# A change to a kernel

A Trainium2 kernel in Tile for eight cores. Each change is traced through the code before it is run; then its result is given, and at the end why.

## The inputs

From the reference program:

~~~python
D_MODEL = 1024
BATCH = 1
SEQ = 1024
DEPTH = 1
ATTN_HEADS = 8
ATTN_HEAD_DIM = 64
ATTN_V_DIM = 2 * ATTN_HEAD_DIM
ATTN_WIDTH = ATTN_HEADS * 2 * ATTN_HEAD_DIM
Q_BLOCK = 128
CONV_WIDTH = 512
CONV_K = 3
POOL_WINDOWS = (2, 4, 8, 16)
POOL_GROUP = 128
POOL_WIDTH = POOL_GROUP * len(POOL_WINDOWS)
N_BRANCH = 3
D_FF = -(-8 * D_MODEL // (3 * 256)) * 256
EPS = 1e-6
OFF_Q = 0
OFF_K = OFF_Q + ATTN_WIDTH
OFF_V = OFF_K + ATTN_WIDTH
OFF_CB = OFF_V + ATTN_WIDTH
OFF_CC = OFF_CB + CONV_WIDTH
OFF_CH = OFF_CC + CONV_WIDTH
OFF_POOL = OFF_CH + CONV_WIDTH
OFF_GATE = OFF_POOL + POOL_WIDTH
IN_COLS = OFF_GATE + N_BRANCH * D_MODEL
kernel_name = "hybrid_diffattn_conv_pool_gated"
_drawn_inputs = setup_float32
def setup_float32(seed: int = 0) -> dict:
    key = jax.random.key(0)
    ks = jax.random.split(key, 24)
    f32 = jnp.float32
    nrm = lambda k, shape, fan_in: jax.random.normal(k, shape, f32) * fan_in ** -0.5
    gain = lambda k, shape: 1.0 + 0.02 * jax.random.normal(k, shape, f32)
    L, D = DEPTH, D_MODEL
    return {
        "x": jax.random.normal(ks[0], (BATCH, SEQ, D), f32),
        "g_pre_mix": gain(ks[1], (L, D)),
        "w_in": nrm(ks[2], (L, D, IN_COLS), D),
        "b_gate": 0.02 * jax.random.normal(ks[3], (L, N_BRANCH * D), f32),
        "lambda_q1": 0.1 * jax.random.normal(ks[4], (L, ATTN_HEAD_DIM), f32),
        "lambda_k1": 0.1 * jax.random.normal(ks[5], (L, ATTN_HEAD_DIM), f32),
        "lambda_q2": 0.1 * jax.random.normal(ks[6], (L, ATTN_HEAD_DIM), f32),
        "lambda_k2": 0.1 * jax.random.normal(ks[7], (L, ATTN_HEAD_DIM), f32),
        "subln_g": gain(ks[8], (L, ATTN_V_DIM)),
        "w_attn_proj": nrm(ks[9], (L, ATTN_WIDTH, D), ATTN_WIDTH),
        "conv_w": nrm(ks[10], (L, CONV_K, CONV_WIDTH), CONV_K),
        "w_conv_proj": nrm(ks[11], (L, CONV_WIDTH, D), CONV_WIDTH),
        "pool_w": nrm(ks[12], (L, len(POOL_WINDOWS), POOL_GROUP, POOL_GROUP), POOL_GROUP),
        "pool_scale": 1.0 + 0.1 * jax.random.normal(ks[13], (L, POOL_WIDTH), f32),
        "w_pool_proj": nrm(ks[14], (L, POOL_WIDTH, D), POOL_WIDTH),
        "w_out": nrm(ks[15], (L, D, D), D),
        "g_post_mix": gain(ks[16], (L, D)),
        "g_pre_ffn": gain(ks[17], (L, D)),
        "w_gate_up": nrm(ks[18], (L, D, 2 * D_FF), D),
        "w_down": nrm(ks[19], (L, D_FF, D), D_FF),
        "g_post_ffn": gain(ks[20], (L, D)),
    }
def setup_float32(seed=0):
    import zlib
    import numpy as np
    out = dict(_drawn_inputs(seed))
    spreads = {}
    factors = {'b_gate': 8.0,
     'lambda_k1': 4.161,
     'lambda_q2': 4.429,
     'subln_g': 6.254,
     'g_post_mix': 3.472,
     'g_pre_ffn': 3.462,
     'g_post_ffn': 18.538,
     'pool_scale': 2.692}
    for name, (base, spread) in spreads.items():
        noise = np.random.default_rng([zlib.crc32(name.encode()), seed]).standard_normal(out[name].shape)
        drawn = base * np.exp(spread * noise) if base else spread * noise
        out[name] = __import__('jax').numpy.asarray(drawn.astype(out[name].dtype))
    for name, factor in factors.items():
        out[name] = (out[name] * factor).astype(out[name].dtype)
    return out
def setup_inputs():
    return {k: jnp.asarray(v).astype(jnp.bfloat16) for k, v in setup_float32(0).items()}
~~~

## The kernel

This version passes the check below.

~~~python
import numpy as np
from concourse import mybir
import concourse.bass as bass
BF = mybir.dt.bfloat16
F32 = mybir.dt.float32
AF = mybir.ActivationFunctionType
ALU = mybir.AluOpType
AX = mybir.AxisListType
ET = mybir.EngineType
G8 = [list(range(8))]
EPS = 1e-6
NEG = -30000.0
OFF_Q, OFF_K, OFF_V = 0, 1024, 2048
OFF_CB, OFF_CC, OFF_CH, OFF_POOL, OFF_GATE = 3072, 3584, 4096, 4608, 5120
DFF = 2816
KB = 1024
PIECES = ((0, 512), (512, 256), (768, 256))
def input_shard_spec():
    return {}
def _bands():
    bf = mybir.dt.np(BF)
    t = np.zeros((8, 128, 8, 128), np.float64)
    a = np.arange(128)
    dist = a[None, :] - a[:, None]
    for r in range(8):
        w = 2 ** (r // 2 + 1)
        t[r, :, 0] = dist == 1
        t[r, :, 1] = dist == 2
        t[r, :, 2] = dist + 128 == 1
        t[r, :, 3] = dist + 128 == 2
        t[r, :, 4] = ((dist >= 0) & (dist < w)) / w - (dist == 0)
        t[r, :, 5] = (dist + 128 < w) / w
        first = ((dist >= 0) & (dist < w)) / np.minimum(a + 1, w)[None, :] - (dist == 0)
        t[r, :, 6] = first.astype(bf).astype(np.float64)
        t[r, :, 7] = first - t[r, :, 6]
    return t.astype(bf)
def kernel(tc, ins, outs):
    nc = tc.nc
    out = outs[0]
    sync, act, dve, pool, pe = nc.sync, nc.scalar, nc.vector, nc.gpsimd, nc.tensor
    btab = nc.inline_tensor(_bands(), name="band_table")
    w_in = ins["w_in"][0]
    x_in = ins["x"][0]
    pid = sync.partition_id()
    with (
        tc.sbuf_pool(name="big", bufs=1) as big,
        tc.sbuf_pool(name="mix", bufs=1) as mix,
        tc.sbuf_pool(name="con", bufs=1) as con,
        tc.sbuf_pool(name="tmp", bufs=2) as tmp,
        tc.psum_pool(name="ps", bufs=1) as psp,
        tc.manual_schedule(),
    ):
        def bt(shape, dt, name, off):
            return big.tile(shape, dt, name=name, offset=off)
        def mt(shape, dt, name, off, **kw):
            return mix.tile(shape, dt, name=name, offset=off, **kw)
        def ps1(shape=(128, 512), dt=F32):
            return psp.tile(list(shape), dt, name="b1", tag="b1", bufs=4)
        def ps2():
            return psp.tile([128, 1024], F32, name="b2", tag="b2", bufs=2)
        xsh = [bt([128, 4, 1024], BF, f"xs{h}", 8 * h * KB) for h in range(2)]
        xs = lambda i: xsh[i // 4][:, i % 4, :]
        xT = bt([128, 8, 1024], BF, "xT", 16 * KB)
        wi = bt([128, 8, 1024], BF, "wi", 32 * KB)
        wap = bt([128, 8, 1024], BF, "wap", 48 * KB)
        wcp = bt([128, 4, 1024], BF, "wcp", 64 * KB)
        wpp = bt([128, 4, 1024], BF, "wpp", 72 * KB)
        wo = bt([128, 8, 1024], BF, "wo", 80 * KB)
        guf = [bt([128, 8, 2, 512], BF, f"gu{b}", (96 + 16 * b) * KB) for b in range(3)]
        T = 144
        def ld_x(i):
            sync.dma_start(out=xs(i), in_=x_in[i * 128:(i + 1) * 128, :])
        def ld_w(dst0, n, src0, mul):
            sync.dma_start(
                out=wi[:, :, dst0:dst0 + n],
                in_=w_in[:, bass.ds(pid * mul + src0, n)].rearrange("(k p) n -> p k n", p=128),
            )
        rows = con.tile([32, 128], BF, name="rows")
        R_GPRE, R_GFFN, R_PSC, R_BG, R_SUB, R_LAM = 0, 8, 16, 20, 23, 24
        pool.memset(rows[:], 0.0)
        ident = con.tile([128, 128], BF, name="ident")
        maskn = con.tile([128, 128], BF, name="maskn")
        pool.memset(ident[:], 0.0)
        pool.affine_select(out=ident[:], in_=ident[:], compare_op=ALU.not_equal, fill=1.0,
                           base=0, pattern=[[-1, 128]], channel_multiplier=1)
        ones = con.tile([128, 128], F32, name="ones")
        pool.memset(ones[:], 1.0)
        pool.memset(maskn[:], 0.0)
        pool.affine_select(out=maskn[:], in_=maskn[:], compare_op=ALU.is_ge, fill=NEG,
                           base=0, pattern=[[-1, 128]], channel_multiplier=1)
        mhalf = con.tile([128, 1], F32, name="mhalf")
        pool.memset(mhalf[:], -0.5)
        def row(r, src, n=1, w=128):
            sync.dma_start(out=rows[r:r + n, 0:w], in_=src)
        vec = lambda nm: ins[nm][0].rearrange("(c p) -> c p", p=128)
        ld_x(0)
        row(R_GPRE, vec("g_pre_mix"), 8)
        for i in range(1, 4):
            ld_x(i)
        ld_w(0, 128, OFF_Q, 128)
        ld_w(128, 128, OFF_K, 128)
        row(R_SUB, ins["subln_g"][0:1, :])
        row(R_BG, ins["b_gate"][0][bass.ds(pid * 384, 384)].rearrange("(c p) -> c p", p=128), 3)
        ld_w(256, 128, OFF_V, 128)
        row(R_LAM, ins["lambda_q1"][0:1, :], 1, 64)
        row(R_LAM + 1, ins["lambda_k1"][0:1, :], 1, 64)
        ld_x(4)
        row(R_LAM + 2, ins["lambda_q2"][0:1, :], 1, 64)
        row(R_LAM + 3, ins["lambda_k2"][0:1, :], 1, 64)
        ld_x(5)
        row(R_PSC, vec("pool_scale"), 4)
        row(R_GFFN, vec("g_pre_ffn"), 8)
        ld_x(6)
        ld_x(7)
        ld_w(384, 64, OFF_CB, 64)
        ld_w(448, 64, OFF_POOL, 64)
        ld_w(512, 64, OFF_CC, 64)
        ld_w(576, 64, OFF_CH, 64)
        cwb = con.tile([128, 3, 64], BF, name="cwb")
        sync.dma_start(out=cwb[:], in_=ins["conv_w"][0:1, :, bass.ds(pid * 64, 64)].to_broadcast([128, 3, 64]))
        ld_w(640, 384, OFF_GATE, 384)
        bands = mt([128, 8, 128], BF, "bands", 23 * KB)
        sync.dma_start(out=bands[:], in_=btab[bass.ds(pid, 1), :, :, :].rearrange("o p a b -> (o p) a b"))
        xown = con.tile([128, 1024], BF, name="xown")
        gpm = con.tile([128, 1024], BF, name="gpm")
        gpf = con.tile([128, 1024], BF, name="gpf")
        poolw = mt([128, 4, 128], BF, "poolw", 25 * KB)
        sync.dma_start(out=xown[:], in_=x_in[bass.ds(pid * 128, 128), :])
        sync.dma_start(out=poolw[:], in_=ins["pool_w"][0].rearrange("g c d -> c g d"))
        sync.dma_start(out=wcp[:], in_=ins["w_conv_proj"][0].rearrange("(k p) n -> p k n", p=128))
        sync.dma_start(out=wpp[:], in_=ins["w_pool_proj"][0].rearrange("(k p) n -> p k n", p=128))
        for nm_, t_ in (("w_attn_proj", wap), ("w_out", wo)):
            for hf_ in range(2):
                sync.dma_start(out=t_[:, hf_ * 4:(hf_ + 1) * 4, :],
                               in_=ins[nm_][0][hf_ * 512:(hf_ + 1) * 512, :].rearrange("(k p) n -> p k n", p=128))
        sync.dma_start(out=gpm[:], in_=ins["g_post_mix"][0:1, :].to_broadcast([128, 1024]))
        sync.dma_start(out=gpf[:], in_=ins["g_post_ffn"][0:1, :].to_broadcast([128, 1024]))
        wgu = ins["w_gate_up"][0]
        def ld_gu(t, b):
            n = min(512, DFF - b * 512)
            for u in range(2):
                sync.dma_start(out=t[:, :, u, :n],
                               in_=wgu[:, u * DFF + b * 512:u * DFF + b * 512 + n].rearrange("(k p) n -> p k n", p=128))
        for b in range(2):
            ld_gu(guf[b], b)
        def rstd_of(dst, ss):
            pool.tensor_scalar(out=dst, in0=ss, scalar1=EPS, scalar2=None, op0=ALU.add)
            pool.tensor_tensor(out=dst, in0=dst, in1=mhalf[:].to_broadcast(list(dst.shape)), op=ALU.pow)
        cols = con.tile([128, 32], F32, name="cols")
        gpre = cols[:, R_GPRE:R_GPRE + 8]
        gffn = cols[:, R_GFFN:R_GFFN + 8]
        psc = cols[:, R_PSC:R_PSC + 4]
        bgh = con.tile([128, 3], F32, name="bgh")
        subs = con.tile([128, 1], F32, name="subs")
        nlam = con.tile([128, 1], F32, name="nlam")
        gprec = con.tile([128, 8], F32, name="gprec")
        def small_g():
            p = psp.tile([128, 2048], BF, name="b2", tag="b2", bufs=2)
            pe.transpose(p[:, 0:8], rows[0:8, :], ident[0:8, 0:8])
            dve.tensor_copy(out=gprec[:], in_=p[:, 0:8])
        lp = con.tile([64, 2], F32, name="lp")
        def small_rest():
            p = ps1((128, 32), BF)
            pe.transpose(p[:], rows[:], ident[0:32, 0:32])
            dve.tensor_copy(out=cols[:], in_=p[:])
            for j in range(2):
                pool.tensor_tensor(out=lp[:, j:j + 1], in0=cols[0:64, R_LAM + 2 * j:R_LAM + 2 * j + 1],
                                   in1=cols[0:64, R_LAM + 2 * j + 1:R_LAM + 2 * j + 2], op=ALU.mult)
        def small_lam():
            p = ps1((128, 2))
            pe.matmul(p[:], ones[0:64, :], lp[:], start=True, stop=True)
            lexp = con.tile([128, 2], F32, name="lexp")
            act.activation(out=lexp[:], in_=p[:], func=AF.Exp)
            dve.scalar_tensor_tensor(out=nlam[:], in0=lexp[:, 1:2], scalar=-0.2, in1=lexp[:, 0:1], op0=ALU.add, op1=ALU.subtract)
            dve.tensor_scalar(out=subs[:], in0=cols[:, R_SUB:R_SUB + 1], scalar1=0.8, scalar2=None, op0=ALU.mult)
            dve.tensor_scalar(out=bgh[:], in0=cols[:, R_BG:R_BG + 3], scalar1=0.5, scalar2=None, op0=ALU.mult)
        xss = con.tile([128, 8], F32, name="xss")
        xr = con.tile([128, 8], F32, name="xr")
        Rb = bt([128, 512], F32, "Rb", 4 * KB)
        dg = bt([128, 4, 128], F32, "dg", 6 * KB)
        def junk_of(eng, w=1024):
            n = "ja" if eng is act else "jd"
            return tmp.tile([128, 1024], BF, name=n, tag=n, bufs=1)[:, :w]
        def sq(i, eng):
            junk = junk_of(eng)
            if eng is act:
                act.activation(out=junk, in_=xs(i), func=AF.Square, scale=1.0 / 32, accum_out=xss[:, i:i + 1])
            else:
                dve.scalar_tensor_tensor(out=junk, in0=xs(i), scalar=1.0 / 1024, in1=xs(i),
                                         op0=ALU.mult, op1=ALU.mult, accum_out=xss[:, i:i + 1])
        def rs4(h):
            s = slice(4 * h, 4 * h + 4)
            rstd_of(xr[:, s], xss[:, s])
        def xfirst():
            pts = [ps1((128, 1024), BF) for _ in range(4)]
            for i in range(4):
                for c in range(8):
                    pe.transpose(pts[c // 2][:, (c % 2) * 512 + i * 128:(c % 2) * 512 + (i + 1) * 128], xs(i)[:, c * 128:(c + 1) * 128], ident[:])
                sq(i, dve if i % 2 else act)
            rs4(0)
            for c in (0, 4, 1, 5, 2, 6, 3, 7):
                src = pts[c // 2][:, (c % 2) * 512:(c % 2) * 512 + 512]
                if c < 4:
                    dve.tensor_scalar(out=xT[:, c, 0:512], in0=src, scalar1=gprec[:, c:c + 1], scalar2=None, op0=ALU.mult)
                else:
                    act.activation(out=xT[:, c, 0:512], in_=src, func=AF.Copy, scale=gprec[:, c:c + 1])
        def rmm():
            for i in range(4):
                dve.tensor_scalar(out=dg[:, i, :], in0=ident[:], scalar1=xr[:, i:i + 1], scalar2=None, op0=ALU.mult)
            p = ps1()
            for i in range(4):
                pe.matmul(p[:, i * 128:(i + 1) * 128], ones[:], dg[:, i, :], start=True, stop=True)
            act.copy(out=Rb[:], in_=p[:])
        def xnorm1():
            sq(7, dve)
            rs4(1)
        def xscale1():
            for i in range(4, 8):
                dve.tensor_scalar(out=xs(i), in0=xs(i), scalar1=xr[:, i:i + 1], scalar2=None, op0=ALU.mult)
        def xtrans1(c0, c1):
            for c in range(c0, c1):
                pt = ps1((128, 512), BF)
                for j in range(4):
                    pe.transpose(pt[:, j * 128:(j + 1) * 128], xsh[1][:, j, c * 128:(c + 1) * 128], ident[:])
                d = xT[:, c, 512:1024]
                if c % 2:
                    dve.tensor_scalar(out=d, in0=pt[:], scalar1=gprec[:, c:c + 1], scalar2=None, op0=ALU.mult)
                else:
                    act.activation(out=d, in_=pt[:], func=AF.Copy, scale=gprec[:, c:c + 1])
        qT = bt([128, 1024], BF, "qT", (T + 0) * KB)
        kT = bt([128, 1024], BF, "kT", (T + 2) * KB)
        V = bt([128, 8, 128], BF, "V", (T + 4) * KB)
        def proj_T(col, h):
            p = ps1()
            for n, k in enumerate((0, 4, 1, 5, 2, 6, 3, 7)):
                pe.matmul(p[:], wi[:, k, col:col + 128], xT[:, k, h * 512:(h + 1) * 512], start=(n == 0), stop=(n == 7))
            return p
        def qk(h, col, dst):
            p = proj_T(col, h)
            d = dst[:, h * 512:(h + 1) * 512]
            if h == 0:
                return lambda: dve.scalar_tensor_tensor(out=d, in0=p[:], scalar=1.0 if col else 0.125, in1=Rb[:], op0=ALU.mult, op1=ALU.mult)
            if col:
                dve.tensor_copy(out=d, in_=p[:])
            else:
                act.activation(out=d, in_=p[:], func=AF.Copy, scale=0.125)
        def v_(h):
            p = ps1()
            for j in range(4):
                s = 4 * h + j
                for k in range(8):
                    pe.matmul(p[:, j * 128:(j + 1) * 128], xT[:, k, s * 128:(s + 1) * 128], wi[:, k, 256:384],
                              start=(k == 0), stop=(k == 7))
            if h:
                act.copy(out=V[:, 4:8, :], in_=p[:].rearrange("p (a b) -> p a b", a=4))
            else:
                for j in range(4):
                    act.activation(out=V[:, j, :], in_=p[:, j * 128:(j + 1) * 128], func=AF.Copy, scale=xr[:, j:j + 1])
        GP = bt([128, 8, 128], BF, "GP", 0)
        Uc = bt([128, 8, 64], F32, "Uc", 2 * KB)
        UW = bt([128, 3, 8, 64], BF, "UW", 8 * KB)
        cps = bt([128, 8, 128], BF, "cps", 11 * KB)
        def cp(h, b):
            p = ps1()
            for j in range(2):
                s = 4 * h + 2 * b + j
                for k in range(8):
                    pe.matmul(p[:, j * 256:(j + 1) * 256], xT[:, k, s * 128:(s + 1) * 128], wi[:, k, 384:640],
                              start=(k == 0), stop=(k == 7))
            hc = tmp.tile([128, 2, 64], F32, name="hc")
            s0 = 4 * h + 2 * b
            pv = p[:].rearrange("p (a b) -> p a b", a=2)
            if h:
                act.copy(out=GP[:, s0:s0 + 2, :], in_=pv[:, :, 0:128])
                act.copy(out=hc[:], in_=pv[:, :, 192:256])
                dve.tensor_tensor(out=Uc[:, s0:s0 + 2, :], in0=pv[:, :, 128:192], in1=hc[:], op=ALU.mult)
            else:
                for j in range(2):
                    r = xr[:, s0 + j:s0 + j + 1]
                    act.activation(out=GP[:, s0 + j, :], in_=pv[:, j, 0:128], func=AF.Copy, scale=r)
                    act.activation(out=hc[:, j, :], in_=pv[:, j, 192:256], func=AF.Copy, scale=r)
                for j in range(2):
                    r = xr[:, s0 + j:s0 + j + 1]
                    dve.scalar_tensor_tensor(out=Uc[:, s0 + j, :], in0=pv[:, j, 128:192], scalar=r, in1=hc[:, j, :],
                                             op0=ALU.mult, op1=ALU.mult)
        def taps():
            for j in range(3):
                pool.tensor_tensor(out=UW[:, j], in0=Uc[:], in1=cwb[:, j:j + 1, :].to_broadcast([128, 8, 64]), op=ALU.mult)
        def convpool():
            f = lambda t: t.rearrange("p a b -> p (a b)")
            p = ps1()
            pe.matmul(p[:], ident[:], f(UW[:, 2]), start=True, stop=False)
            pe.matmul(p[:], bands[:, 0, :], f(UW[:, 1]), start=False, stop=False)
            pe.matmul(p[:], bands[:, 1, :], f(UW[:, 0]), start=False, stop=False)
            pe.matmul(p[:, 64:], bands[:, 2, :], f(UW[:, 1, 0:7]), start=False, stop=False)
            pe.matmul(p[:, 64:], bands[:, 3, :], f(UW[:, 0, 0:7]), start=False, stop=True)
            dve.tensor_tensor(out=cps[:, :, 0:64], in0=p[:].rearrange("p (a b) -> p a b", a=8), in1=GP[:, :, 0:64], op=ALU.mult)
            p = ps1()
            pe.matmul(p[:, 0:64], bands[:, 6, :], GP[:, 0, 64:128], start=True, stop=False)
            pe.matmul(p[:, 0:64], bands[:, 7, :], GP[:, 0, 64:128], start=False, stop=True)
            p3 = p[:].rearrange("p (a b) -> p a b", a=8)
            pe.matmul(p3[:, 1:8, :], bands[:, 4, :], GP[:, 1:8, 64:128], start=True, stop=False)
            pe.matmul(p3[:, 1:8, :], bands[:, 5, :], GP[:, 0:7, 64:128], start=False, stop=True)
            act.copy(out=cps[:, :, 64:128], in_=p3)
        ats = bt([128, 8, 128], BF, "ats", (T + 14) * KB)
        atr = mt([128, 8, 128], BF, "atr", 13 * KB)
        cpr = mt([128, 2, 512], BF, "cpr", 15 * KB)
        gts = mt([128, 3, 8, 128], BF, "gts", 0)
        gtr = mt([128, 24, 128], BF, "gtr", 17 * KB)
        def gate(h, g):
            p = proj_T(640 + g * 128, h)
            t = tmp.tile([128, 512], F32, name="gt", tag="f32s", bufs=2)
            if h == 0:
                dve.tensor_tensor(out=t[:], in0=p[:], in1=Rb[:], op=ALU.mult)
            act.activation(out=t[:], in_=p[:] if h else t[:], func=AF.Tanh, scale=0.5, bias=bgh[:, g:g + 1])
            dve.tensor_scalar(out=gts[:, g, 4 * h:4 * h + 4, :].rearrange("p a b -> p (a b)"), in0=t[:],
                              scalar1=0.5, scalar2=0.5, op0=ALU.mult, op1=ALU.add)
        st_ = {}
        def S(i):
            W = (i + 1) * 128
            if i < 4:
                s = ps2()
                sc = [s[:, 0:W], s[:, 512:512 + W]]
            else:
                sc = [ps2()[:, 0:W] for _ in range(2)]
            for c in range(2):
                for n0 in range(0, W, 512):
                    n = min(512, W - n0)
                    pe.matmul(sc[c][:, n0:n0 + n], qT[c * 64:(c + 1) * 64, i * 128:W], kT[c * 64:(c + 1) * 64, n0:n0 + n],
                              start=True, stop=(n0 + n < W))
            for c in range(2):
                pe.matmul(sc[c][:, i * 128:W], ident[:], maskn[:], start=False, stop=True)
            nm = tmp.tile([128, 2], F32, name="nm")
            ll = tmp.tile([128, 2], F32, name="ll")
            if i < 4:
                dve.tensor_reduce(out=nm[:], in_=s[:].rearrange("p (c w) -> p c w", c=2)[:, :, 0:W], axis=AX.X, op=ALU.max, negate=True)
            Ps = []
            for c in range(2):
                if i >= 4:
                    dve.tensor_reduce(out=nm[:, c:c + 1], in_=sc[c], axis=AX.X, op=ALU.max, negate=True)
                P = big.tile([128, 1024], BF, name=f"P{c}", tag=f"P{c}", offset=(T + 6 + 4 * c) * KB, bufs=2)
                act.activation(out=P[:, :W], in_=sc[c], func=AF.Exp, bias=nm[:, c:c + 1], accum_out=ll[:, c:c + 1])
                Ps.append(P)
            st_[i] = (Ps, ll)
        def DD(i):
            Ps, ll = st_[i]
            rr = tmp.tile([128, 2], F32, name="rr")
            dve.reciprocal(out=rr[:], in_=ll[:])
            D = tmp.tile([128, 2, 128], BF, name="D")
            dve.tensor_scalar(out=D[:, 0, :], in0=ident[:], scalar1=rr[:, 0:1], scalar2=None, op0=ALU.mult)
            dve.tensor_scalar(out=D[:, 1, :], in0=ident[:], scalar1=rr[:, 1:2], scalar2=nlam[:], op0=ALU.mult, op1=ALU.mult)
            st_[i] = (Ps, D)
        def PT(i):
            Ps, D = st_[i]
            PTt = mix.tile([128, 8, 128], BF, name="PT", tag="PT", offset=6 * KB, bufs=2)
            st_[i] = PTt
            for j0 in range(0, i + 1, 4):
                nb = min(4, i + 1 - j0)
                p = ps1()
                for jj in range(nb):
                    for c in range(2):
                        pe.matmul(p[:, jj * 128:(jj + 1) * 128], Ps[c][:, (j0 + jj) * 128:(j0 + jj + 1) * 128], D[:, c, :],
                                  start=(c == 0), stop=(c == 1))
                d = PTt[:, j0:j0 + nb, :].rearrange("p a b -> p (a b)")
                if j0:
                    act.copy(out=d, in_=p[:, :nb * 128])
                else:
                    dve.tensor_copy(out=d, in_=p[:, :nb * 128])
        def PV(i):
            PTt = st_[i]
            o = ps1((128, 128))
            for j in range(i + 1):
                pe.matmul(o[:], PTt[:, j, :], V[:, j, :], start=(j == 0), stop=(j == i))
            oj = tmp.tile([128, 128], F32, name="oj")
            os_ = tmp.tile([128, 1], F32, name="os")
            orr = tmp.tile([128, 1], F32, name="orr")
            act.activation(out=oj[:], in_=o[:], func=AF.Square, scale=float(128 ** -0.5), accum_out=os_[:])
            rstd_of(orr[:], os_[:])
            st_[i] = (o, orr)
        def yn(i):
            o, orr = st_[i]
            y = tmp.tile([128, 128], BF, name="y")
            dve.tensor_scalar(out=y[:], in0=o[:], scalar1=orr[:], scalar2=None, op0=ALU.mult)
            st_[i] = y
        def Y(i):
            yt = ps1((128, 128), BF)
            pe.transpose(yt[:], st_[i][:], ident[:])
            act.activation(out=ats[:, i, :], in_=yt[:], func=AF.Copy, scale=subs[:])
        st = con.tile([128, 16], F32, name="st")
        cc2 = mt([128, 4, 128], BF, "cc2", 10 * KB)
        pp2 = mt([128, 4, 128], BF, "pp2", 11 * KB)
        pq = mt([128, 4, 128], BF, "pq", 12 * KB)
        v3 = lambda t: t.rearrange("p (a b) -> p a b", b=128)
        m1 = mt([128, 1024], F32, "m1", 23 * KB)
        m2 = mt([128, 1024], F32, "m2", 0)
        mT = mt([128, 8, 128], BF, "mT", 4 * KB)
        def projD(wt, yt, nk, use, two=False, hs=(0, 1)):
            for h in hs:
                p = ps2()[:, 0:512] if two else ps1()
                for d in range(4):
                    for k in range(nk):
                        pe.matmul(p[:, d * 128:(d + 1) * 128], wt[:, k, (4 * h + d) * 128:(4 * h + d + 1) * 128], yt[:, k, :],
                                  start=(k == 0), stop=(k == nk - 1))
                use(h, p)
        def cptrans():
            for dst, lo in ((pp2, 64), (cc2, 0)):
                p = ps1((128, 512), BF)
                for j in range(4):
                    pe.transpose(p[:, j * 128:(j + 1) * 128], cpr[:, lo // 64, j * 128:(j + 1) * 128], ident[:])
                if lo:
                    act.copy(out=dst[:].rearrange("p a b -> p (a b)"), in_=p[:])
                else:
                    dve.tensor_copy(out=dst[:].rearrange("p a b -> p (a b)"), in_=p[:])
            p = ps1()
            for g in range(4):
                pe.matmul(p[:, g * 128:(g + 1) * 128], poolw[:, g, :], pp2[:, g, :], start=True, stop=True)
            dve.tensor_tensor(out=pq[:], in0=v3(p[:]), in1=psc.rearrange("p (a o) -> p a o", o=1).to_broadcast([128, 4, 128]), op=ALU.mult)
        def cproj(h):
            def use(h, p):
                dve.tensor_tensor(out=v3(m1[:])[:, 4 * h:4 * h + 4], in0=v3(p[:]), in1=gtr[:, 8 + 4 * h:12 + 4 * h, :], op=ALU.mult)
            projD(wcp, cc2, 4, use, hs=(h,))
        def pproj():
            def use(h, p):
                sl = slice(512 * h, 512 * h + 512)
                dve.tensor_tensor(out=v3(m2[:])[:, 4 * h:4 * h + 4], in0=v3(p[:]), in1=gtr[:, 16 + 4 * h:20 + 4 * h, :], op=ALU.mult)
                pool.tensor_tensor(out=m1[:, sl], in0=m1[:, sl], in1=m2[:, sl], op=ALU.add)
            projD(wpp, pq, 4, use)
        with tc.collective(replica_groups=G8, shared_outs=[cpr[:], atr[:], gtr[:]], sems=3) as cc:
            small_g()
            xfirst()
            fq = qk(0, 0, qT)
            sq(4, act)
            rmm()
            fq()
            sq(5, act)
            qk(0, 128, kT)()
            sq(6, act)
            small_rest()
            v_(0)
            xnorm1()
            small_lam()
            S(0); xscale1(); S(1); DD(0)
            cp(0, 0); PT(0); xtrans1(0, 4); DD(1); cp(0, 1); PV(0)
            S(2); yn(0); xtrans1(4, 8); PT(1); DD(2); qk(1, 0, qT); Y(0); PV(1)
            act.activation(out=junk_of(act), in_=xown[:], func=AF.Square, scale=1.0 / 32, accum_out=st[:, 0:1])
            S(3); yn(1); qk(1, 128, kT); PT(2); DD(3); gate(0, 0); Y(1); PV(2)
            S(7); yn(2); v_(1); PT(3); cp(1, 0); DD(7); cp(1, 1); Y(2); PV(3)
            S(6); yn(3); taps(); gate(0, 1); PT(7); DD(6); gate(0, 2); Y(3); PV(7)
            S(5); yn(7); convpool(); PT(6); DD(5); gate(1, 0); Y(7); PV(6)
            inc = cc.remote_dma_broadcast_einops(cpr[:].rearrange("p t (r c) -> p t r c", r=8), cps[:].rearrange("p s (t c) -> p s t c", t=2),
                                                 remote_sem=cc.sems[0], rearrange="R p S t c -> S p t R c")
            cc.wait_inc(cc.sems[0], inc, acquire=[cpr[:]])
            S(4); yn(6); gate(1, 1); PT(5); DD(4); gate(1, 2); Y(6); PV(5)
            inc = cc.remote_dma_broadcast_einops(gtr[:].rearrange("p (r g) c -> p r g c", g=3), gts[:], remote_sem=cc.sems[2], rearrange="R p g S c -> S p R g c")
            cc.wait_inc(cc.sems[2], inc, acquire=[gtr[:]])
            PT(4); yn(5); PV(4); Y(5); cptrans(); yn(4); cproj(0); Y(4)
            inc = cc.remote_dma_broadcast_einops(atr[:], ats[:], remote_sem=cc.sems[1], rearrange="R p S c -> S p R c")
            cc.wait_inc(cc.sems[1], inc, acquire=[atr[:]])
            cproj(1)
            pproj()
        dve.tensor_copy(out=guf[2][0:1, 0, 0, 0:1], in_=atr[0:1, 0, 0:1])
        ld_gu(guf[2], 2)
        gul = [bt([128, 8, 2, 512 if b < 2 else 256], BF, f"gu{3 + b}", 16 * b * KB) for b in range(3)]
        for b in range(3):
            ld_gu(gul[b], 3 + b)
        gus = guf + gul
        wd = [bt([128, 4, 1024], BF, f"wd{k}", (48 + 8 * k) * KB) for k in (2, 3, 0, 1)]
        wd.append(bt([128, 4, 1024], BF, "wd4", 80 * KB))
        wd.append(bt([128, 2, 1024], BF, "wd5", 88 * KB))
        for k in range(6):
            n = 4 if k < 5 else 2
            sync.dma_start(out=wd[k][:], in_=ins["w_down"][0][k * 512:k * 512 + n * 128, :].rearrange("(k p) n -> p k n", p=128))
        def use(h, p):
            for q in range(2):
                g = slice(4 * h + 2 * q, 4 * h + 2 * q + 2)
                dve.tensor_tensor(out=v3(m2[:])[:, g], in0=v3(p)[:, 2 * q:2 * q + 2], in1=gtr[:, g, :], op=ALU.mult)
            for q in range(2):
                s = slice(512 * h + 256 * q, 512 * h + 256 * q + 256)
                g = slice(4 * h + 2 * q, 4 * h + 2 * q + 2)
                dve.tensor_tensor(out=mT[:, g, :].rearrange("p a b -> p (a b)"), in0=m1[:, s], in1=m2[:, s], op=ALU.add)
        projD(wap, atr, 8, use, True)
        mg = mt([128, 1024], BF, "mg", 0)
        xm = mt([128, 1024], F32, "xm", 10 * KB)
        hT = mt([128, 8, 128], BF, "hT", 8 * KB)
        sx = con.tile([128, 3, 4], F32, name="sx")
        sm = con.tile([128, 4], F32, name="sm")
        D2 = mt([128, 2, 128], BF, "D2", 6 * KB)
        def post(n, s, w):
            act.activation(out=junk_of(act, w), in_=mg[:, s], func=AF.Square, scale=1.0 / 32, accum_out=sx[:, 1, n:n + 1])
            dve.scalar_tensor_tensor(out=junk_of(dve, w), in0=mg[:, s], scalar=2.0 / 1024, in1=xown[:, s], op0=ALU.mult, op1=ALU.mult,
                                     accum_out=sx[:, 2, n:n + 1])
            if n == 1:
                for j in range(3):
                    pool.tensor_scalar(out=sm[:, j:j + 1], in0=sx[:, j, 0:1], scalar1=sx[:, j, 1:2],
                                       scalar2=0.0 if j else EPS, op0=ALU.add, op1=ALU.add)
                pool.tensor_scalar(out=st[:, 0:1], in0=st[:, 0:1], scalar1=EPS, scalar2=None, op0=ALU.add)
        prev = None
        for n, (lo, w) in enumerate(PIECES):
            s = slice(lo, lo + w)
            p = ps1()
            for k in range(8):
                pe.matmul(p[:, :w], mT[:, k, :], wo[:, k, s], start=(k == 0), stop=(k == 7))
            act.activation(out=junk_of(act, w), in_=p[:, :w], func=AF.Square, scale=1.0 / 32, accum_out=sx[:, 0, n:n + 1])
            dve.tensor_tensor(out=mg[:, s], in0=p[:, :w], in1=gpm[:, s], op=ALU.mult)
            if prev:
                post(*prev)
            prev = (n, s, w)
        post(*prev)
        pool.tensor_tensor(out=st[:, 1:2], in0=sm[:, 0:1], in1=sx[:, 0, 2:3], op=ALU.add)
        pool.tensor_tensor(out=st[:, 1:2], in0=st[:, 1:2], in1=mhalf[:], op=ALU.pow)
        dve.tensor_tensor(out=sm[:, 1:3], in0=sm[:, 1:3], in1=sx[:, 1:3, 2], op=ALU.add)
        r1 = st[:, 1:2]
        dve.tensor_scalar(out=st[:, 2:3], in0=sm[:, 1:2], scalar1=r1, scalar2=sm[:, 2:3], op0=ALU.mult, op1=ALU.add)
        dve.tensor_scalar(out=st[:, 3:4], in0=st[:, 2:3], scalar1=r1, scalar2=st[:, 0:1], op0=ALU.mult, op1=ALU.add)
        pool.tensor_tensor(out=st[:, 4:5], in0=st[:, 3:4], in1=mhalf[:], op=ALU.pow)
        r2 = st[:, 4:5]
        dve.tensor_scalar(out=D2[:, 0, :], in0=ident[:], scalar1=r2, scalar2=None, op0=ALU.mult)
        dve.tensor_scalar(out=D2[:, 1, :], in0=ident[:], scalar1=r2, scalar2=r1, op0=ALU.mult, op1=ALU.mult)
        for q in range(2):
            pt = ps1()
            for j in range(4):
                c = slice((4 * q + j) * 128, (4 * q + j + 1) * 128)
                pe.matmul(pt[:, j * 128:(j + 1) * 128], xown[:, c], D2[:, 0, :], start=True, stop=False)
                pe.matmul(pt[:, j * 128:(j + 1) * 128], mg[:, c], D2[:, 1, :], start=False, stop=True)
            for j in range(4):
                c = 4 * q + j
                if j >= 2:
                    dve.tensor_scalar(out=hT[:, c, :], in0=pt[:, j * 128:(j + 1) * 128], scalar1=gffn[:, c:c + 1], scalar2=None, op0=ALU.mult)
                else:
                    act.activation(out=hT[:, c, :], in_=pt[:, j * 128:(j + 1) * 128], func=AF.Copy, scale=gffn[:, c:c + 1])
        for n in range(2):
            s = slice(n * 512, (n + 1) * 512)
            dve.scalar_tensor_tensor(out=xm[:, s], in0=mg[:, s], scalar=r1, in1=xown[:, s], op0=ALU.mult, op1=ALU.add)
        hf = mt([128, 22, 128], BF, "hf", 17 * KB)
        for b in range(6):
            nb = 4 if b < 5 else 2
            pgu = []
            for u in range(2):
                p = ps1()
                for j in range(nb):
                    for k in range(8):
                        pe.matmul(p[:, j * 128:(j + 1) * 128], gus[b][:, k, u, j * 128:(j + 1) * 128], hT[:, k, :],
                                  start=(k == 0), stop=(k == 7))
                pgu.append(p)
            n = nb * 128
            t = tmp.tile([128, 512], F32, name="ft", tag="f32s", bufs=2)
            act.activation(out=t[:, :n], in_=pgu[0][:, :n], func=AF.Tanh, scale=0.5)
            t2 = tmp.tile([128, 512], F32, name="ft2", tag="f32s", bufs=2)
            dve.scalar_tensor_tensor(out=t2[:, :n], in0=t[:, :n], scalar=1.0, in1=pgu[0][:, :n], op0=ALU.add, op1=ALU.mult)
            dve.scalar_tensor_tensor(out=hf[:, 4 * b:4 * b + nb, :].rearrange("p a b -> p (a b)"), in0=t2[:, :n], scalar=0.5,
                                     in1=pgu[1][:, :n], op0=ALU.mult, op1=ALU.mult)
        fg = mt([128, 1024], F32, "fg", 0)
        ob = mt([128, 1024], BF, "ob", 4 * KB)
        for n, (lo, w) in enumerate(PIECES):
            s = slice(lo, lo + w)
            p = ps1()
            for f in range(22):
                pe.matmul(p[:, :w], hf[:, f, :], wd[f // 4][:, f % 4, s], start=(f == 0), stop=(f == 21))
            act.activation(out=junk_of(act, w), in_=p[:, :w], func=AF.Square, scale=1.0 / 32, accum_out=st[:, 5 + n:6 + n])
            dve.tensor_tensor(out=fg[:, s], in0=p[:, :w], in1=gpf[:, s], op=ALU.mult)
            if n == 1:
                pool.tensor_scalar(out=st[:, 8:9], in0=st[:, 5:6], scalar1=st[:, 6:7], scalar2=EPS, op0=ALU.add, op1=ALU.add)
        pool.tensor_tensor(out=st[:, 15:16], in0=st[:, 8:9], in1=st[:, 7:8], op=ALU.add)
        pool.tensor_tensor(out=st[:, 15:16], in0=st[:, 15:16], in1=mhalf[:], op=ALU.pow)
        oall = [bt([128, 8, 512], BF, f"oall{n}", (96 + 8 * n) * KB) for n in range(2)]
        with tc.collective(replica_groups=G8, shared_outs=[oall[0][:], oall[1][:]], sems=2) as cc:
            for n in range(2):
                s = slice(n * 512, (n + 1) * 512)
                dve.scalar_tensor_tensor(out=ob[:, s], in0=fg[:, s], scalar=st[:, 15:16], in1=xm[:, s], op0=ALU.mult, op1=ALU.add)
                inc = cc.remote_dma_broadcast_einops(oall[n][:], ob[:, s], remote_sem=cc.sems[n], repeat="R p c -> S p R c")
                cc.wait_inc(cc.sems[n], inc, acquire=[oall[n][:]])
        for n in range(2):
            sync.dma_start(out=out[0].rearrange("(r p) c -> p r c", p=128)[:, :, n * 512:(n + 1) * 512], in_=oall[n][:])
~~~

## The check

Each version is built for the chip and then run in the instruction-level simulator with its race detector on. The run must end, and the outputs must be finite and agree with the reference within bounds. A version can fail by a data race, a semaphore race, a deadlock, NaN or inf, wrong values, a read of memory that it has not written, or a refusal by the build. The simulator fills memory that was never written with NaN and refuses most reads of bytes that still belong to an earlier tile. Tile gives a tile its slot at its first write; tiles of one tag take their slots in the order in which the code first writes them, while other ready work may be reordered; a deadlock over slots is found when the kernel is built.

## Change 1, to the kernel above

~~~diff
--- before.py
+++ after.py
@@ -1,6 +1,7 @@
 import numpy as np
 from concourse import mybir
 import concourse.bass as bass
+from concourse.libnrt import PhysicalAddress, get_dma_mask_from_physical, logical_to_physical_core_id
 BF = mybir.dt.bfloat16
 F32 = mybir.dt.float32
 AF = mybir.ActivationFunctionType
@@ -562,12 +563,23 @@
                 pool.tensor_scalar(out=st[:, 8:9], in0=st[:, 5:6], scalar1=st[:, 6:7], scalar2=EPS, op0=ALU.add, op1=ALU.add)
         pool.tensor_tensor(out=st[:, 15:16], in0=st[:, 8:9], in1=st[:, 7:8], op=ALU.add)
         pool.tensor_tensor(out=st[:, 15:16], in0=st[:, 15:16], in1=mhalf[:], op=ALU.pow)
-        oall = [bt([128, 8, 512], BF, f"oall{n}", (96 + 8 * n) * KB) for n in range(2)]
-        with tc.collective(replica_groups=G8, shared_outs=[oall[0][:], oall[1][:]], sems=2) as cc:
-            for n in range(2):
-                s = slice(n * 512, (n + 1) * 512)
+        NP = 2
+        W = 1024 // NP
+        oall = [bt([128, 8, W], BF, f"oall{n}", (96 + 16 // NP * n) * KB) for n in range(NP)]
+        with tc.collective(replica_groups=G8, shared_outs=[o[:] for o in oall], sems=NP) as cc:
+            for n in range(NP):
+                s = slice(n * W, (n + 1) * W)
                 dve.scalar_tensor_tensor(out=ob[:, s], in0=fg[:, s], scalar=st[:, 15:16], in1=xm[:, s], op0=ALU.mult, op1=ALU.add)
-                inc = cc.remote_dma_broadcast_einops(oall[n][:], ob[:, s], remote_sem=cc.sems[n], repeat="R p c -> S p R c")
-                cc.wait_inc(cc.sems[n], inc, acquire=[oall[n][:]])
-        for n in range(2):
-            sync.dma_start(out=out[0].rearrange("(r p) c -> p r c", p=128)[:, :, n * 512:(n + 1) * 512], in_=oall[n][:])
+            for arm in tc.SwitchCoreId([ET.Pool, ET.SP], n=128):
+                first = arm.logical - arm.logical % 8
+                phys = [logical_to_physical_core_id(first + r, 0, trn_type="TRN2") for r in range(8)]
+                masks = [get_dma_mask_from_physical(p, phys[0]) for p in phys]
+                rank = arm.logical % 8
+                root = PhysicalAddress.from_phys(phys[0])
+                for n in range(NP):
+                    cc.remote_dma(oall[n][:, rank, :], ob[:, n * W:(n + 1) * W], remote_sem=cc.sems[n],
+                                  pid=root.pnc, routing_id=root.rid, dma_engine_mask=masks[rank])
+                if rank == 0:
+                    for n in range(NP):
+                        cc.wait_inc(cc.sems[n], sum(bin(m).count("1") for m in masks), acquire=[oall[n][:]])
+                        sync.dma_start(out=out[0].rearrange("(r p) c -> p r c", p=128)[:, :, n * W:(n + 1) * W], in_=oall[n][:])
~~~

### Trace

1. The diff, in order.
- Import hunk: adds `PhysicalAddress`, `get_dma_mask_from_physical` and `logical_to_physical_core_id`, used only in the tail.
- `NP = 2`, `W = 1024 // NP`: the same two pieces, now named.
- `oall`: shape `[128, 8, W]`, offset `(96 + 16 // NP * n) * KB`; `big` pool.
- `tc.collective(...)`: `shared_outs` as a list over `oall`, `sems=NP`.
- The DVE line writing `ob[:, s]` stays. The broadcast and the wait on every core go.
- `for arm in tc.SwitchCoreId([ET.Pool, ET.SP], n=128)`: per-core code. Each core sends its two pieces to the first core of its group. Only `rank == 0` waits, then stores to `out`, inside the collective.
- The store loop that ran on all cores is removed.

2. Sizes and places. `W = 512` and `16 // 2 = 8`, so `oall[0]` sits at 96 KB and `oall[1]` at 104 KB. Each holds 8 * 512 * 2 = 8192 bytes per partition. These are the old numbers exactly, covering 96..112 KB, which is the storage of `guf[0]`. No other pool grows, so space cannot be the fault.

3. Who used 96..112 KB before? `guf[0]` feeds the `b == 0` matmuls of the gate and up product. Every core's `ob` depends on `st[:, 15:16]`, which depends on all 22 `hf` chunks, so a sender has finished with its own `guf[0]`. Could a fast sender overwrite the root's `guf[0]` while the root still reads it? The root's own `ob` does not order another core. The region is still declared in `shared_outs=[o[:] for o in oall]`, the same declaration the broadcast relied on for that hand-over. The printed lines keep that protection in place; its inside is not printed.

4. Source data. For n = 0, DVE writes `ob[:, 0:512]` from `fg`, `st[:, 15:16]` and `xm`; for n = 1 it writes `ob[:, 512:1024]`. Both writes now come before the switch. The arm reads `ob[:, n * W:(n + 1) * W]`, so 0:512 and 512:1024. Does the leftover `s` matter? It equals `slice(512, 1024)` after the loop, but the arm never uses it. Every byte sent has a writer under the same name, and Tile derives the DVE-to-DMA dependency from the tile access.

5. Destination indexing by hand.
- Logical 0: `first = 0`, `rank = 0`; it writes `oall[0][:, 0, :]` and `oall[1][:, 0, :]` at itself.
- Logical 3: `first = 0`, `rank = 3`; it writes slot 3 at core 0.
- Logical 7: `rank = 7`; it writes slot 7.
- Logical 127, an arm no core of an eight-core run takes: `first = 120`, `rank = 7`, in bounds.

The slices are [128, 512] on both sides. Eight senders cover slots 0..7, disjoint, so no two remote writes share bytes.

6. Layout against the old result. The broadcast used `repeat="R p c -> S p R c"`: receiver S holds sender R's rows at index R. The new slot `rank` on the root is the same index. The store `"(r p) c -> p r c"` places slot r at rows r * 128 to r * 128 + 127. Core r's `xown` came from `x_in[bass.ds(pid * 128, 128), :]`, so rows match as long as `pid` equals `arm.logical % 8`. With eight cores in one group numbered 0..7, that holds.

7. Semaphore count. The root waits for `sum(bin(m).count("1") for m in masks)`. Each sender passes `dma_engine_mask=masks[rank]`, the mask computed from its own physical core to `phys[0]`. Does a remote DMA add one per engine in its mask? The Trainium skill on DMA says a DMA's semaphore counts participating engines, each engine's last descriptor being a strongly ordered +1. It also says that HWDGE has the sequencer write the remaining 16 − k, and that SWDGE has all 16 engines post. Those statements concern ordinary local DMAs; for a remote DMA with an explicit mask the Trainium skill does not say. The sum over eight senders fits one +1 per masked engine. If the primitive added 16 regardless, the wait could pass early; if fewer, it would hang. The printed lines do not settle it, though one mask serves both the send and the sum.

8. Can different increments meet one wait? Piece 0 uses `cc.sems[0]` and piece 1 uses `cc.sems[1]`, at the root. Each receives exactly eight DMAs, one per rank, and the wait asks for the total. The skill's warning about two in-flight DMAs on one semaphore concerns waiting for a partial count; here the threshold is the full sum of everything ever sent to that semaphore. A wait that an unfinished set can satisfy is therefore absent, given step 7's count.

9. Repeated traces of `wait_inc`. The loop has 128 arms, and `rank == 0` holds in 16 of them (0, 8, ..., 120). If the builder kept a running expected value across arms, later arms would wait for multiples. The first such arm is logical 0, and it is the only one an eight-core run executes as root. Its wait is the first traced, so its threshold is the plain sum either way.

10. Deadlock check. Non-root cores issue two sends and wait for nothing from peers' data. The root issues its own two sends, both to itself, before its first `wait_inc`. The other seven contributions therefore need no progress of the root beyond entering the collective, and no cycle of waits forms. Non-root `cc.sems` receive no increments, and no printed line waits on them.

11. The store on the root. For n = 0, `wait_inc(..., acquire=[oall[0][:]])` stands before the `sync.dma_start` that reads `oall[0]`; n = 1 follows likewise. SP is in the switch's engine list, as SP issues the store, and Pool is listed too. `sync.dma_start` moves SBUF to DRAM, legal on that queue. All 1024 rows and columns 0:512 and 512:1024 are stored, so the root's `out` is complete. No read of unwritten `oall` occurs on other cores, because their arms contain no store.

12. What of `out` on cores 1..7? The removed loop wrote it on every core; now nothing does. If the check compares every core's output, those buffers hold NaN fill. The check speaks of "the outputs" without naming which core's copy. The code treats core 0's copy as the result, and `out` has no other declared sharding. This is the main exposure and cannot be closed from the kernel text.

13. Builder acceptance. The names imported are library helpers whose definitions are not printed. `cc.remote_dma` and `wait_inc` inside an arm, with uneven waits across arms, could be refused by a balance check, but no printed line shows one. Nothing is sent to PSUM or from a wrong dtype: BF on both sides.

14. Weighing. The arithmetic of places, slots, rows and semaphore totals is consistent, and the protocol has no cycle. The riskiest new access is the root's read of `oall[n]`, closed by `cc.wait_inc(cc.sems[n], sum(...), acquire=[oall[n][:]])`. The remaining doubts are the unwritten `out` on seven cores, which would show as NaN, and builder rules on waits in arms. The forecast is a narrow pass.

Verdict before the run: it passes the check (chance of passing: 56 in 100).

### Result

The version passed the check.

## Why change 1 passed

A near version read memory that it had not written, or went out of bounds:

~~~text
concourse.bass_interp.WorkerFailure: Worker process crashed during simulation: 2 (exit code 1), 4 (exit code 1), 5 (exit code 1), 6 (exit code 1)
Worker 2 raised RuntimeError: Attempt to read data for sbuf tensor oall0_1810 (id: 207) accessed memory that's potentially conflicting with
- gu0_121 (line 55, id: 14)
(The other workers' errors are in this exception's `raised`, and on stderr.)
~~~

From that version to this one:

~~~diff
--- before.py
+++ after.py
@@ -571,5 +571,5 @@
                 s = slice(n * W, (n + 1) * W)
                 dve.scalar_tensor_tensor(out=ob[:, s], in0=fg[:, s], scalar=st[:, 15:16], in1=xm[:, s], op0=ALU.mult, op1=ALU.add)
-            for arm in tc.SwitchCoreId([ET.Pool], n=128):
+            for arm in tc.SwitchCoreId([ET.Pool, ET.SP], n=128):
                 first = arm.logical - arm.logical % 8
                 phys = [logical_to_physical_core_id(first + r, 0, trn_type="TRN2") for r in range(8)]
@@ -583,4 +583,3 @@
                     for n in range(NP):
                         cc.wait_inc(cc.sems[n], sum(bin(m).count("1") for m in masks), acquire=[oall[n][:]])
-        for n in range(NP):
-            sync.dma_start(out=out[0].rearrange("(r p) c -> p r c", p=128)[:, :, n * W:(n + 1) * W], in_=oall[n][:])
+                        sync.dma_start(out=out[0].rearrange("(r p) c -> p r c", p=128)[:, :, n * W:(n + 1) * W], in_=oall[n][:])
~~~

The easiest place to break was the read of `oall[n]` by the store to `out`. Only the root's two buffers are filled: every arm's `cc.remote_dma` targets `phys[0]`, and only an arm with `rank == 0` announces `cc.wait_inc(..., acquire=[oall[n][:]])`. On the other seven cores nothing writes `oall`, so 96..112 KB there was last written as `guf[0]`.

In this version `sync.dma_start(out=out[0]...)` stands under `if rank == 0:`, directly after that `wait_inc`. The read happens only where the data arrives. `wait_inc` executes nothing itself; the store waits because it later reads the acquired buffer, and inside the arm it waits for that arm's count. The switch's engine list also gains `ET.SP`, the store being issued from SP.

The near version kept the store after the switch, on every core, with only `ET.Pool` switched. Workers 2, 4, 5 and 6, none of them the root, crashed; worker 2's message names a read of `oall0_1810` conflicting with `gu0_121`, which is `guf[0]`. The rule, from the message and the check's text, is that most reads of bytes still belonging to an earlier tile are refused, and this store's read is one of them.

On a chip. No chip run of this version is shown, and a pass in the simulator leaves that open.

The trace in hindsight. The forecast was right. Step 11 decided it: the store sits in the root's arm after `wait_inc`, and the arms that the other seven cores take have no store. Step 3 names `guf[0]` as the former owner, the tile in the message.

Step 10 treats `wait_inc` as a wait that the root reaches only after its own two sends. The sends do stand before it in the code, but that order is not what prevents a cycle: `wait_inc` executes nothing and holds no engine; inside the root's arm only the store waits for that arm's count. Step 10 is false in "Non-root `cc.sems` receive no increments": the join after the switch pads the arms that announce less up to the largest count over the arms.

Steps 3, 7, 9 and 13 rested partly on unprinted builder behaviour. The pass settles for the checker the count of step 7, uneven waits in arms in step 13, and the unwritten `out` on seven cores in step 12.

To carry over. When an all-core broadcast becomes a send to one root, check that every read of the receive buffer, including the final store, runs only on the core that receives and acquires it.
